# A change to a kernel

A Trainium2 kernel in raw Bass. Each change is traced through the code before it is run; then its result is given, and at the end why.

## The inputs

From the reference program:

~~~python
D_MODEL = 1024
BATCH = 1
SEQ = 256
DEPTH = 2
N_MIXERS = 4
ALPHA = (2 * DEPTH) ** 0.25
BETA = (8 * DEPTH) ** -0.25
LN_EPS = 1e-5
ML_HEADS = 4
ML_DV = D_MODEL // ML_HEADS
ML_DK = ML_DV // 2
ML_CHUNK = 64
ML_IN = 2 * ML_HEADS * ML_DK + 2 * D_MODEL + 4 * ML_HEADS
GLA_HEADS = 4
GLA_DK = D_MODEL // 2 // GLA_HEADS
GLA_DV = D_MODEL // GLA_HEADS
GLA_RANK = 16
GLA_TAU = 16.0
GLA_CHUNK = 32
GLA_IN = 2 * GLA_HEADS * GLA_DK + 2 * D_MODEL + 2 * GLA_RANK
LRU_WIDTH = D_MODEL
LRU_BLOCKS = 4
LRU_BW = LRU_WIDTH // LRU_BLOCKS
CONV_WIDTH = 4
LRU_C = 8.0
LRU_IN = 2 * LRU_WIDTH
MLA_HEADS = 8
MLA_NOPE = 128
MLA_ROPE = 64
MLA_DV = 128
MLA_Q_RANK = 384
MLA_KV_RANK = 256
MLA_IN = MLA_Q_RANK + MLA_KV_RANK + MLA_ROPE
ROPE_THETA = 10000.0
Q_BLOCK = 128
N_EXPERTS = 16
EXPERT_FF = 1024
CAPACITY_FACTOR = 2
N_MLSTM = (DEPTH - 0 + N_MIXERS - 1) // N_MIXERS
N_GLA = (DEPTH - 1 + N_MIXERS - 1) // N_MIXERS
N_LRU = (DEPTH - 2 + N_MIXERS - 1) // N_MIXERS
HEAD_DIM = 64
def setup_inputs(seed=0):
    out = dict(first_inputs(seed))
    for name, value in second_inputs(seed + 1).items():
        if name != "x":
            out[name + "_2"] = value
    for name, value in third_inputs(seed + 2).items():
        if name != "x":
            out[name + "_3"] = value
    return out
def setup_inputs(seed=0):
    import zlib
    import numpy as np
    out = dict(_drawn_inputs(seed))
    spreads = {}
    factors = {'mlstm_norm_g': 3.41,
     'gla_norm_g': 3.893,
     'l0_norm_g_2': 4.005,
     'l0_nsa_gate_b_2': 5.298,
     'l0_cmp_pe_k_2': 8.0,
     'mem_norm_g_2': 8.0,
     'pool_scale_3': 2.822,
     'c_w_in_3': 5.794,
     'c_w_out_3': 5.714,
     'rel_bias_3': 8.0,
     'final_norm_3': 2.789}
    for name, (base, spread) in spreads.items():
        noise = np.random.default_rng([zlib.crc32(name.encode()), seed]).standard_normal(out[name].shape)
        drawn = base * np.exp(spread * noise) if base else spread * noise
        out[name] = jnp.asarray(drawn.astype(out[name].dtype))
    for name, factor in factors.items():
        out[name] = (out[name] * factor).astype(out[name].dtype)
    return out
~~~

## The kernel

This version passes the check below. Parts that the changes do not touch are left out, as marked.

~~~python
import math
from contextlib import ExitStack, contextmanager
import numpy as np
import concourse.bass as bass
from concourse import mybir
F32 = mybir.dt.float32
F32R = mybir.dt.float32r
I32 = mybir.dt.int32
ALU = mybir.AluOpType
ACT = mybir.ActivationFunctionType
AX = mybir.AxisListType.X
P = 128
T = 256
TT = T // P
D = 1024
DC = D // P
BANK = 512
# ... lines 18 to 21 left out
HIGHS = 2 * (SLOTS - RING)
LEAD = HIGHS - 1
# ... lines 24 to 91 left out
class Machine:
# ... lines 93 to 114 left out
        self.xT_r = self.place("xT_halves", [P, DC, 2, T], F32R, self.at["xT"])
# ... lines 116 to 121 left out
        self.ps = ctx.enter_context(nc.psum_tensor("accumulators", [P, 8, BANK], F32))
# ... lines 123 to 126 left out
        self.block = None
# ... lines 128 to 131 left out
        self.late = None
        self.slot_loaded = [ctx.enter_context(nc.semaphore(f"slot{i}_loaded")) for i in range(SLOTS)]
        self.used = ctx.enter_context(nc.semaphore("weights_used"))
# ... lines 135 to 163 left out
    def add_unit(self, stream, u, parts, sizes):
        slots = range(RING) if sizes else range(SLOTS)
        slot = min(slots, key=lambda i: (self.free_at[i], i))
        after = self.free_at[slot]
# ... lines 168 to 170 left out
        for size in sizes:
            q = min(range(HIGHS), key=lambda i: (self.high_free[i], i))
            home = RING + q // 2
            piece = Piece(len(self.pieces), stream, u, at, size, q, max(self.high_free[q], self.free_at[home]))
# ... lines 175 to 190 left out
        after = max(self.free_at[slot:slot + 2])
# ... lines 192 to 213 left out
    def highs(self, act, end):
        while self.highs_made < min(end, len(self.pieces)):
            p = self.pieces[self.highs_made]
            if p.start == 0:
                p.stream.wait_loaded(act, p.unit)
            if p.after > 0:
                act.wait_ge(self.used, p.after)
            act.copy(p.high(), p.raw()).then_inc(self.high_ready, 1)
            self.highs_made += 1
# ... lines 223 to 264 left out
    def stage(self, title, *names, joined=False):
        mine, other = self.sets[self.turn], self.sets[1 - self.turn]
        self.turn = 1 - self.turn
        assert len(names) <= SET
        self.stages += 1
        if not joined:
            self.close()
            self.block = self.region.enter_context(self.nc.Block(f"{title}_s{self.stages}", no_gpsimd_drain=True))
            self.xT_made = None
        else:
            self.entries += 4
        entries, before = self.entries, self.stages - 1
        @self.block.gpsimd
        def _(pool):
            if joined:
                pool.wait_ge(self.entered, entries)
            pool.sem_clear(range(other[0].num, other[-1].num + 1))
            pool.sem_inc(self.cleared, 1)
        if joined:
            @self.block.sync
            def _(sp):
                sp.wait_ge(self.cleared, before)
                sp.sem_inc(self.entered, 1)
            @self.block.tensor
            def _(pe):
                pe.wait_ge(self.cleared, before)
            @self.block.scalar
            def _(act):
                act.wait_ge(self.cleared, before)
                act.sem_inc(self.entered, 1)
            @self.block.vector
            def _(dve):
                dve.wait_ge(self.cleared, before)
                dve.sem_inc(self.entered, 1)
        yield self.block, {n: mine[i] for i, n in enumerate(names)}
# ... lines 300 to 310 left out
        self.n, self.stream, self.unit, self.start, self.size, self.buffer, self.after = n, stream, unit, start, size, buffer, after
# ... lines 312 to 319 left out
class Stream:
# ... lines 321 to 342 left out
    def wait_used(self, eng, u):
        eng.wait_ge(self.m.used, self.end[u])
    def piece(self, i):
        return self.pieces[0][0].n + i
# ... lines 347 to 402 left out
def three(pe, out, left, right, start, stop, **kw):
    for i, (a, b) in enumerate(PASSES):
        last = pe.matmul(out, left[a], right[b], start=(start and i == 0), stop=(stop and i == 2), **kw)
    return last
# ... lines 407 to 413 left out
def bview(ap, axis, n):
    u = ap.unsqueeze(axis)
    shape = list(u.shape)
    shape[axis] = n
    return u.to_broadcast(shape)
class RmsTail:
# ... lines 420 to 451 left out
    def residual(self, dve, s, acc, add, last, t, h):
# ... lines 453 to 457 left out
        dve.scalar_tensor_tensor(self.half(t, h), acc(t, h), by, self.half(t, h), ALU.mult, ALU.add).then_inc(s["residual"], 1)
    def warm_root(self, act, s):
        act.activation(self.warm, self.m.const("ones")[:, 0:1], ACT.Sqrt).then_inc(s["warmed"], 1)
    def scalar(self, act, s):
# ... lines 462 to 469 left out
        def high(t, c):
            act.wait_ge(s["turned"], (DC * t + c) // 2 + 1)
            act.activation(self.m.xT_r[:, c, 0, t * P:(t + 1) * P], self.turn(t, c), ACT.Copy, scale=gain[:, c:c + 1]).then_inc(s["scalar_moved"], 1)
# ... lines 473 to 498 left out
    def vector(self, dve, s, acc, add, last):
# ... lines 500 to 522 left out
        def low(t, c):
            dve.wait_ge(s["scalar_moved"], (DC * t + c) // 2 * 2 + 2)
            dve.scalar_tensor_tensor(self.m.xT_r[:, c, 1, t * P:(t + 1) * P], self.turn(t, c), gain[:, c:c + 1],
                                     self.m.xT_r[:, c, 0, t * P:(t + 1) * P].bitcast(F32), ALU.mult, ALU.subtract).then_inc(s["vector_moved"], 1)
# ... lines 527 to 551 left out
class LateTail(RmsTail):
# ... lines 553 to 555 left out
        self.rows_of = m.work[:, 2048:2304]
    def pair(self, c):
        bank = ((4, 5, 6, 7) if self.bank == 4 else (4, 5, 2, 3))[c // 2]
# ... lines 559 to 574 left out
    def spread(self, pe, spread):
# ... lines 576 to 579 left out
        last.then_inc(spread, 1)
        pe.sem_inc(m.entered, 1)
        m.late = None
    def moved(self, dve, spread, spread_moved):
        dve.wait_ge(spread, 1)
        dve.tensor_copy(self.rows_of, self.m.ps[:, 6, 0:T]).then_inc(spread_moved, 1)
        dve.wait_ge(spread_moved, 1)
    def scalar(self, act, s):
# ... lines 588 to 594 left out
        def high(c):
            act.wait_ge(s["turned"], c // 2 + 1)
            act.activation(self.m.xT_r[:, c, 0, :], self.pair(c), ACT.Copy, scale=gain[:, c:c + 1]).then_inc(s["scalar_moved"], 1)
# ... lines 598 to 620 left out
    def vector(self, dve, s, acc, add, last):
# ... lines 622 to 624 left out
        def low(c):
            dve.wait_ge(s["scalar_moved"], c // 2 * 2 + 2)
            dve.scalar_tensor_tensor(self.m.xT_r[:, c, 1, :], self.pair(c), gain[:, c:c + 1],
                                     self.m.xT_r[:, c, 0, :].bitcast(F32), ALU.mult, ALU.subtract).then_inc(s["vector_moved"], 1)
# ... lines 629 to 639 left out
        self.m.late = self
# ... lines 641 to 665 left out
class LnTail:
# ... lines 667 to 761 left out
    def normed(self, dve, s, residual):
# ... lines 763 to 765 left out
        def piece(t, h):
            residual(t, h).then_inc(s["residual"], 1)
# ... lines 768 to 810 left out
class Out:
    def __init__(self, m, stream, chunks, lhs, tail, bank=0, hidden=None):
        self.m, self.stream, self.chunks, self.lhs, self.tail, self.bank, self.hidden = m, stream, chunks, lhs, tail, bank, hidden
        tail.bank = (bank + 4) % 8
# ... lines 815 to 820 left out
    def product(self, pe, i, t, h, last=False):
# ... lines 822 to 847 left out
    def highs(self, act, i):
        self.m.highs(act, self.stream.piece(i))
# ... lines 850 to 855 left out
    def vector(self, dve, s, add=1.0):
# ... lines 857 to 860 left out
        self.m, self.stream, self.chunks, self.tail = m, stream, chunks, tail
# ... lines 862 to 915 left out
def mlstm(m, in_stream, out_stream, tail):
# ... lines 917 to 940 left out
    spread = m.ps[:, 5, :].rearrange("p (d t) -> p d t", d=2)
# ... lines 942 to 956 left out
    joined = JoinedOut(m, out_stream, DC, lambda c, t: [x[:, t * P:(t + 1) * P] for x in chunk(c)], tail)
    with m.stage("mlstm", *proj.names, *joined.names, "exp_in", "exp_out", "gates_ready", "rows_turned", "m_ready", "em_ready", "back_turned",
# ... lines 959 to 962 left out
        def _(sp):
# ... lines 964 to 966 left out
            joined.sync(sp, s, lambda eng: eng.wait_ge(s["sums_ready"], 2 * H))
        @block.tensor
        def _(pe):
# ... lines 970 to 1002 left out
            def sums(h, d):
# ... lines 1004 to 1008 left out
                else:
                    pe.wait_ge(s["scaled"], 2 * h + 2)
# ... lines 1011 to 1063 left out
        def _(act):
            def exponentials(h):
                act.wait_ge(s["limited"], 2 * h + 2)
                W = Wt[h % 2]
                act.activation(W[:, 0, 0, :], spread[:, 0, P:T], ACT.Exp, scale=-1.0, bias=cols[:, 0, h, 0, 0:1]).then_inc(s["exp_done"], 1)
                act.activation(W[:, 1, 2, :], spread[:, 1, 0:P], ACT.Exp, scale=-1.0, bias=cols[:, 0, h, 1, 1:2]).then_inc(s["exp_done"], 1)
# ... lines 1070 to 1073 left out
            def scale(h):
                act.wait_ge(s["factors"], 2 * h + 1)
                for t in range(TT):
                    act.activation(h_acc[h][:, t, :], out(t), ACT.Copy, scale=dc[h][:, 0, t:t + 1]).then_inc(s["scaled"], 1)
# ... lines 1078 to 1084 left out
            def between(u, k):
# ... lines 1086 to 1097 left out
                if at == (3, 0):
                    act.wait_ge(s["columns_turned"], 1)
                    for i in range(tiles):
                        _, turned_to, places = m.column_tile(i)
                        act.copy(places, turned_to).then_inc(s["columns_moved"], 1)
# ... lines 1103 to 1125 left out
        def _(dve):
# ... lines 1127 to 1152 left out
            def combine(h):
                acc = h_acc[h]
                dve.wait_ge(s["scaled"], 2 * h + 2)
# ... lines 1156 to 1163 left out
            def normal(h):
                dve.wait_ge(s["std_ready"], h + 1)
                link(dve.reciprocal(rstd[h], rstd[h]))
                for t in range(TT):
                    acc = h_acc[h][:, t, :]
                    link(dve.tensor_scalar(acc, acc, mv[h][:, 2 * t:2 * t + 1], rstd[h][:, t:t + 1], ALU.subtract, ALU.mult))
            def gate(h):
# ... lines 1171 to 1242 left out
def moe(m, stream, layer, tail, after_rows, under=None):
# ... lines 1244 to 1267 left out
    gate, up, down, turn = (bank_pair(k) for k in (0, 2, 4, 6))
# ... lines 1269 to 1275 left out
    with m.stage("moe", "max_ready", "exp_ready", "steps", "aff_ready", "aff_turned", "pos_ready", "pos_turned", "sel_ready", "selg_ready",
# ... lines 1277 to 1298 left out
        def _(pe):
# ... lines 1300 to 1360 left out
            for q in range(QUADS):
                for j in range(0, 3 * DC, 2):
# ... lines 1363 to 1393 left out
                    acc = (gate, up, down)[j // DC]
                    for c in range(4):
                        at = j % DC // 4 * 4 + c
                        for half in range(2):
                            for e in duo:
                                tokens = xin[:, at, q * P + e * CAP:q * P + (e + 1) * CAP] if j < 2 * DC else hT[:, at, e * CAP:(e + 1) * CAP]
                                last = pe.matmul(acc[e * CAP:(e + 1) * CAP, half * BANK:(half + 1) * BANK], tokens,
# ... lines 1401 to 1409 left out
        def _(act):
# ... lines 1411 to 1421 left out
            for t in range(TT):
                act.copy(m.x_permuted[:, t], m.x[:, t, :].rearrange("p (d c) -> p c d", c=DC)).then_inc(s["permuted"], 1)
            xin_first()
            xin_rest(0)
            for q in range(QUADS):
                stream.wait_used(act, STEP * (3 * q + 1) - 1)
                act.activation(sg, gate, ACT.Silu).then_inc(s["gate_done"], 1)
                if q == 0:
                    xin_rest(1)
                    act.wait_ge(s["scatter_turned"], 1)
                    act.copy(scatter[:, 2:4].rearrange("p q t -> p (q t)"), m.ps[:, 7, :]).then_inc(s["scatter_moved"], 1)
# ... lines 1433 to 1439 left out
                act.copy(out[:, 0:BANK], down[:, 0:BANK]).then_inc(s["scalar_half"], 1)
            tail.scalar(act, s)
            m.highs(act, stream_after(m, stream).piece(2))
        @block.vector
        def _(dve):
# ... lines 1445 to 1454 left out
            def chosen(t, e0, e1):
                link(dve.tensor_tensor(sel[:, t, e0:e1], bview(slot_no, 1, e1 - e0), bview(pos[:, t, e0:e1], 2, CAP), ALU.is_equal))
# ... lines 1457 to 1463 left out
            dve.tensor_tensor(aff, logits, bview(rmax, 2, E), ALU.subtract).then_inc(s["max_ready"], 1)
# ... lines 1465 to 1467 left out
            dve.tensor_tensor(aff, aff, bview(rsum, 2, E), ALU.mult).then_inc(s["aff_ready"], 1)
# ... lines 1469 to 1485 left out
            for t in range(TT):
                dve.tensor_tensor(selg[:, t], sel[:, t], bview(aff[:, t, :], 2, CAP), ALU.mult).then_inc(s["selg_ready"], 1)
# ... lines 1488 to 1514 left out
            m.lows(dve, stream_after(m, stream).piece(2))
# ... lines 1516 to 1521 left out
def gla(m, in_stream, out_stream, tail):
# ... lines 1523 to 1562 left out
    joined = JoinedOut(m, out_stream, DC, lambda c, t: [x[:, t * P:(t + 1) * P] for x in chunk(c)], tail)
    with m.stage("gla", *proj.names, *joined.names, "gate_w_scaled", "bias_ready", "gates_made", "sizes", "exp_out", "ln_out", "steps", "sums_ready",
# ... lines 1565 to 1567 left out
        def _(sp):
            in_stream.fill(sp, in_stream.n)
            joined.sync(sp, s, lambda eng: eng.wait_ge(s["out_ready"], H))
        @block.tensor
        def _(pe):
# ... lines 1573 to 1641 left out
            joined.tensor(pe, s, before, lambda: moved(3))
        @block.scalar
        def _(act):
# ... lines 1645 to 1669 left out
            def keep(h):
                act.wait_ge(s["out_ready"], h + 1)
                act.copy(h_acc[h], out).then_inc(s["kept"], 1)
# ... lines 1673 to 1712 left out
            for u in range(n):
                for k in range(4):
                    proj.highs(act, u, k)
# ... lines 1716 to 1719 left out
            joined.scalar(act, s)
        @block.vector
        def _(dve):
# ... lines 1723 to 1743 left out
            def weigh(h):
# ... lines 1745 to 1747 left out
                for d in range(2):
                    keep = m.const("keep_fwd" if d == 0 else "keep_bwd")
                    dve.scalar_tensor_tensor(Wf[h % 2][:, d, 0:2, :], scores(d)[:, 0:2, :], DK ** -0.5, bview(keep, 1, 2), ALU.mult, ALU.mult).then_inc(s["weights_ready"], 1)
# ... lines 1751 to 1759 left out
            def normal(h):
                dve.wait_ge(s["std_ready"], h + 1)
                link(dve.reciprocal(rstd[h], rstd[h]))
                for t in range(TT):
                    acc = h_acc[h][:, t, :]
                    link(dve.tensor_scalar(acc, acc, mv[h][:, 2 * t:2 * t + 1], rstd[h][:, t:t + 1], ALU.subtract, ALU.mult))
            def gate(h):
# ... lines 1767 to 1774 left out
            def between(u, k):
# ... lines 1776 to 1789 left out
                if at == (6, 0):
                    gate(0)
                    gate(1)
# ... lines 1793 to 1811 left out
            gate(2)
            gate(3)
            rest(2)
            rest(3)
            joined.vector(dve, s)
# ... lines 1817 to 1821 left out
def rms_turned(m, src, gain, rows, eps=1e-6):
    gcol = m.columns[gain]
    scaled = m.work[:, 0:2 * D].rearrange("p (t n) -> p t n", t=TT)
# ... lines 1825 to 1830 left out
    with m.stage("rms_turned", "row_steps", "rows_ready", "squares", "mean_ready", "std_ready", "scaled", "steps", "turned", "vector_moved",
                 "scalar_moved") as (block, s):
        @block.scalar
        def _(act):
# ... lines 1835 to 1840 left out
            act.activation(scaled[:, 1, :], src[:, 1, :], ACT.Copy, scale=ss[:, 1:2]).then_inc(s["scaled"], 1)
            for c in range(DC):
                act.wait_ge(s["turned"], c // 2 * 2 + 2)
                act.activation(m.xT_r[:, c, 0, :], half(c), ACT.Copy, scale=gcol[:, c:c + 1]).then_inc(s["scalar_moved"], 1)
        @block.vector
        def _(dve):
# ... lines 1847 to 1854 left out
            dve.tensor_scalar(scaled[:, 0, :], src[:, 0, :], ss[:, 0:1], None, ALU.mult).then_inc(s["steps"], 1)
            for c in range(DC):
                dve.wait_ge(s["scalar_moved"], c // 2 * 2 + 2)
                dve.scalar_tensor_tensor(m.xT_r[:, c, 1, :], half(c), gcol[:, c:c + 1], m.xT_r[:, c, 0, :].bitcast(F32), ALU.mult,
                                         ALU.subtract).then_inc(s["vector_moved"], 1)
        @block.tensor
        def _(pe):
            pe.wait_ge(s["steps"], 2)
            pe.wait_ge(s["scaled"], 1)
            for c in range(DC):
                for t in range(TT):
                    last = pe.transpose(half(c)[:, t * P:(t + 1) * P], scaled[:, t, c * P:(c + 1) * P], ident)
# ... lines 1867 to 1872 left out
class MemoryUnder:
    names = ("memory_loaded", "positions_loaded", "piece_loaded", "squares", "mean_ready", "root_ready", "scaled", "memory_turned", "memory_moved",
# ... lines 1875 to 1877 left out
    def __init__(self, m, a, rows, tiles):
# ... lines 1879 to 1885 left out
        self.late, self.early = w[:, 1024:2048], w[:, 5120:6144]
# ... lines 1887 to 1922 left out
    def tensor(self, pe, s, q, j):
# ... lines 1924 to 1928 left out
        if q == 0 and j in (18, 20):
            if j == 18:
                pe.wait_ge(s["scaled"], TT)
# ... lines 1932 to 1942 left out
        if q in (1, 2) and j in self.STEPS:
# ... lines 1944 to 1949 left out
            for c in range(2):
                x, first, last_one = memT[:, 2 * i + c, :], i == 0 and c == 0, i == 3 and c == 1
                for b in range(2):
                    pe.matmul(m.ps[:, 0, b * T:(b + 1) * T], w[:, c, b * P:(b + 1) * P], x, start=(first and b == 0), stop=last_one, skip_group_check=True)
                for t in range(TT):
                    last = pe.matmul(m.ps[:, 1, t * T:(t + 1) * T], x[:, t * P:(t + 1) * P], w[:, c, T:2 * T], start=(first and t == 0), stop=last_one,
                                     skip_group_check=True)
            last.then_inc(s["piece_used"], 1)
    def scalar(self, act, s, q):
# ... lines 1959 to 1970 left out
        if q in (1, 2):
            act.wait_ge(s["piece_used"], 4 * q)
            act.copy(self.early if q == 1 else self.late, m.ps[:, 0:2, :].rearrange("p b n -> p (b n)")).then_inc(s["kept"], 1)
        if q == 3:
# ... lines 1975 to 1978 left out
            act.copy(self.kept, self.late).then_inc(s["passed_on"], 1)
    def normed(self, dve, s):
# ... lines 1981 to 1985 left out
        for t in range(TT):
            dve.tensor_scalar(self.mem[:, t, :], self.mem[:, t, :], self.ss[:, t:t + 1], None, ALU.mult).then_inc(s["scaled"], 1)
# ... lines 1988 to 1996 left out
    def angles(self, dve, s):
# ... lines 1998 to 2006 left out
        for part in (TURN, TURN_LOW, TURN_LAST):
            link(dve.scalar_tensor_tensor(sin, k, -part, sin, ALU.mult, ALU.add))
# ... lines 2009 to 2014 left out
class Projection:
    SCALAR = ("plain", "silu", "turned", "half_silu", "row_silu", "row_sigmoid", "index", "head_rows", "low_rank")
    VECTOR = ("plain", "swapped", "paired", "index", "gates", "head_rows", "scaled")
# ... lines 2018 to 2031 left out
    def highs(self, act, u, k):
        self.m.highs(act, self.stream.at(u, 2 * k).n + 1 + LEAD)
    def lows(self, dve, u, k):
        self.m.lows(dve, self.stream.at(u, 2 * k).n + 1 + LEAD)
    def quarter(self, pe, s, u, k):
# ... lines 2037 to 2041 left out
        for c in (2 * k, 2 * k + 1):
# ... lines 2043 to 2047 left out
            x = [m.xT_r[:, c, k, :] for k in range(2)]
            def turned(i):
                return three(pe, self.block(u, i), [y[:, i * P:(i + 1) * P] for y in w], x, first and i % 2 == 0, last_one, skip_group_check=True)
            def plain(t, out, a, n, alone=True):
                return three(pe, out, [y[:, t * P:(t + 1) * P] for y in x], [y[:, a:a + n] for y in w], first and (alone or t == 0), last_one,
                             skip_group_check=True)
# ... lines 2054 to 2056 left out
            elif kind in ("gates", "low_rank"):
                last = three(pe, self.banks(u)[0:self.width(u), 0, 0:T], w, x, first, last_one)
# ... lines 2059 to 2073 left out
    def leave_scalar(self, act, s, u):
        kind, z = self.kinds[u], self.places[u]
        if kind in ("paired", "gates", "scaled"):
# ... lines 2077 to 2080 left out
        if kind == "swapped":
            act.copy(z.rearrange("p i t -> p (i t)"), flat).then_inc(s["raw"], 1)
        elif kind == "head_rows":
            act.copy(z[:, 0], banks[:, 0, :].rearrange("p (h n) -> p h n", h=2)).then_inc(s["scalar_freed"], 1)
        elif kind == "low_rank":
            act.copy(z, banks[0:self.width(u), 0, 0:T]).then_inc(s["scalar_freed"], 1)
        elif kind == "turned":
            act.copy(z.rearrange("p i t -> p (i t)"), flat).then_inc(s["scalar_freed"], 1)
        elif kind == "index":
            act.copy(z[0], banks[:, 0, 0:T]).then_inc(s["scalar_freed"], 1)
        elif kind == "plain":
            act.copy(z[:, 0, :], banks[:, 0, 0:self.width(u)]).then_inc(s["scalar_freed"], 1)
# ... lines 2093 to 2096 left out
        else:
            act.copy(z[:, 0:2, :].rearrange("p i t -> p (i t)"), banks[:, 0, :]).then_inc(s["scalar_freed"], 1)
            act.activation(z[:, 2:4, :].rearrange("p i t -> p (i t)"), banks[:, 1, :], ACT.Silu).then_inc(s["scalar_freed"], 1)
    def leave_vector(self, dve, s, u, link):
# ... lines 2101 to 2104 left out
        elif kind == "scaled":
            self.stream.wait_done(dve, u)
            dve.tensor_tensor(z, banks.rearrange("p b (i t) -> p (b i) t", i=2), bview(self.cos, 1, 4), ALU.mult).then_inc(s["vector_freed"], 1)
# ... lines 2108 to 2116 left out
        elif kind == "swapped":
            for h in range(2):
# ... lines 2119 to 2121 left out
                link(dve.tensor_tensor(t, turned, bview(self.sin[rows], 1, 2), ALU.mult))
                if h == 1:
                    dve.sem_inc(s["vector_freed"], 1)
                link(dve.tensor_tensor(zz, zz, bview(self.cos[rows], 1, 2), ALU.mult))
                link(dve.tensor_tensor(zz, zz, t, ALU.add))
            dve.sem_inc(s["rotated"], 1)
        elif kind == "paired":
# ... lines 2129 to 2132 left out
            c, sn = bview(self.cos, 1, 2), bview(self.sin, 1, 2)
# ... lines 2134 to 2141 left out
class Pair:
    def __init__(self, q, k, v, rows, gate, high, low, causal=True, out=((6, 384), (7, 384)), own=None, compressed=None):
        self.q, self.k, self.v, self.rows, self.gate, self.high, self.low = q, k, v, rows, gate, high, low
# ... lines 2145 to 2153 left out
class Heads:
# ... lines 2155 to 2180 left out
    def limit(self, dve, s, i, link):
# ... lines 2182 to 2187 left out
        if u.causal:
            link(dve.scalar_tensor_tensor(L, m.ps[:, 4:6, 0:n], -self.scale, bview(m.const("neg_rows"), 1, 2), ALU.mult, ALU.subtract))
# ... lines 2190 to 2218 left out
    def weigh(self, dve, s, i, link):
# ... lines 2220 to 2232 left out
        if u.compressed:
            dve.tensor_tensor(self.cs[p], self.cs[p], bview(sums[:, 0:2], 2, NCMP), ALU.mult).then_inc(s["weights"], 1)
# ... lines 2235 to 2255 left out
    def move_scalar(self, act, s, i):
        n = self.units[i].length()
        act.wait_ge(s["weights_turned"], i + 1)
        act.copy(self.PT[:, 1, 0:n], self.m.ps[:, 7, 0:n]).then_inc(s["scalar_turned"], 1)
    def answer(self, pe, s, i):
# ... lines 2261 to 2263 left out
        joined = u.rows[0] == u.rows[1]
        for t in range(TT):
            bank, col = u.out[t]
            for k in u.parts(t):
                a = u.at(t, k)
                for b in range(2):
                    last = pe.matmul(m.ps[u.rows[b], bank, col:col + P], u.v(b, k), self.PT[:, b, a * P:(a + 1) * P],
                                     start=(k == 0 and not (joined and b == 1)), stop=(k == u.parts(t)[-1] and not joined), skip_group_check=True)
            if joined:
                rows = slice(32 * t, 32 * t + NCMP)
                last = pe.matmul(m.ps[u.rows[0], bank, col:col + P], u.compressed[1][rows, :], self.ct[rows, :], start=False, stop=True,
                                 skip_group_check=True)
        last.then_inc(s["summed"], 1)
    def sums_out(self, u):
        rows = self.out_rows(u)
        (bank, col), (other, _) = u.out
        if other != bank:
            return self.m.ps[rows, bank:bank + 2, col:col + P]
        return self.m.ps[rows, bank, col:col + T].rearrange("p (t n) -> p t n", t=TT)
    def out_rows(self, u):
        return u.rows[0] if u.rows[0] == u.rows[1] else slice(None)
    def gate(self, dve, s, i):
        u = self.units[i]
        dve.wait_ge(s["summed"], i + 1)
        g = u.gate[self.out_rows(u)].rearrange("p (t n) -> p t n", t=TT)
        dve.tensor_tensor(g, self.sums_out(u), g, ALU.mult).then_inc(s["gated"], 1)
    def high(self, act, s, i):
# ... lines 2291 to 2293 left out
        act.copy(u.high[rows], u.gate[rows]).then_inc(s["high"], 1)
    def low(self, dve, s, i):
# ... lines 2296 to 2298 left out
        dve.tensor_tensor(u.low[rows], u.gate[rows], u.high[rows].bitcast(F32), ALU.subtract).then_inc(s["low"], 1)
# ... lines 2300 to 2313 left out
def even_layer(m, in_stream, out_stream, a, kvm, cos, sin, tiles_stored):
# ... lines 2315 to 2327 left out
    constant, hidden, keys = m.small[:, 74:75], m.small[:, 76:106], m.small[:, 108:123]
# ... lines 2329 to 2355 left out
    tail = RmsTail(m, w[:, 0:256], "l1_norm_g")
# ... lines 2357 to 2360 left out
    with m.stage("even", *proj.names, *heads.names, *tail.names, "pe_turned", "pe_moved", "hidden", "constant_ready", "hidden_ready", "made", "keys_ready",
# ... lines 2362 to 2370 left out
        def _(pe):
            def compress(k):
                for l in range(16 * k, 16 * k + 16):
                    for b in range(2):
                        rows = slice(b * HD, (b + 1) * HD)
                        pe.matmul(m.ps[rows, 7, 0:2 * NCMP].rearrange("p (g n) -> p g n", g=2), w1[rows, l, :],
                                  tokens[rows, :, l:l + 16 * NCMP - 15:16], start=(l == 0), stop=(l == 31), skip_group_check=True)
                        last = pe.matmul(m.ps[rows, 7, 32:33], w1[rows, l, :], pe_columns[rows, l:l + 1], start=False,
                                         stop=(l == 31), skip_group_check=True)
                if k == 1:
                    last.then_inc(s["hidden"], 1)
            def keys_made():
                pe.wait_ge(s["hidden_ready"], 1)
                for g in range(2):
                    pe.matmul(m.ps[g * HD:(g + 1) * HD, 6, 0:NCMP], w2[0:HD, :], hidden[0:HD, g * NCMP:(g + 1) * NCMP], start=True, stop=True)
                    for t in range(TT):
                        last = pe.matmul(m.ps[32 * t:32 * t + NCMP, 6, P + g * HD:P + (g + 1) * HD], hidden[HD:P, g * NCMP:(g + 1) * NCMP],
# ... lines 2388 to 2443 left out
        def _(act):
            def between(u, k):
                if k == 0 and u > 0:
                    proj.leave_scalar(act, s, u - 1)
                if u == 1 and k == 3:
                    act.wait_ge(s["pe_turned"], 1)
                    act.copy(pe_columns, m.ps[:, 6, 0:32]).then_inc(s["pe_moved"], 1)
                if u == 3 and k == 0:
                    act.wait_ge(s["constant_ready"], 1)
                    act.activation(hidden, m.ps[:, 7, 0:2 * NCMP], ACT.Silu, bias=constant).then_inc(s["hidden_ready"], 1)
# ... lines 2454 to 2464 left out
            for u in range(n):
                for k in range(4):
                    proj.highs(act, u, k)
                    between(u, k)
            proj.leave_scalar(act, s, n - 1)
            for i in range(early, apart):
                out.highs(act, 6 + 2 * (i - early))
# ... lines 2472 to 2480 left out
        def _(dve):
            rotary = chain(dve, s["rotary_steps"])
            link = chain(dve, s["head_steps"])
            def between(u, k):
                if u > 0 and k == (1 if proj.kinds[u - 1] == "swapped" else 0):
                    proj.leave_vector(dve, s, u - 1, rotary)
                if u == 3 and k == 0:
                    dve.wait_ge(s["hidden"], 1)
# ... lines 2489 to 2492 left out
                    dve.tensor_tensor(gates, gates, bview(gate_bias, 1, TT), ALU.add).then_inc(s["biased"], 1)
# ... lines 2494 to 2506 left out
                if u >= first:
# ... lines 2508 to 2511 left out
                    else:
# ... lines 2513 to 2517 left out
                        heads.gate(dve, s, i)
# ... lines 2519 to 2524 left out
            for i in range(early, apart):
# ... lines 2526 to 2533 left out
                heads.gate(dve, s, i)
# ... lines 2535 to 2538 left out
            heads.gate(dve, s, apart)
# ... lines 2540 to 2545 left out
def odd_layer(m, in_stream, out_stream, a, kvm, cos, sin):
    H = RET_HEADS
    ar, w = m.arena, m.work
    RQ, RK, RV, RZ, EQ_EZ = (0, 7), (1, 8), (2, 3, 9, 10), (4, 5, 11, 12), 6
# ... lines 2550 to 2564 left out
    v, gate = ([rows(u) for u in us] for us in (RV, RZ))
    high = [blocks(u, m.arena_r) for u in RZ]
    low = [blocks(u, m.arena_r) for u in RQ[:1] + RK[:1] + RQ[1:] + RK[1:]]
# ... lines 2568 to 2571 left out
    tail = LateTail(m, w[:, 0:256], "ffn1_norm_0", a["final_norm_g_2"], w[:, 5120:6144])
    product = Out(m, out_stream, len(chunks), lambda c, t: [x[:, t * P:(t + 1) * P] for x in chunks[c]], tail)
    with m.stage("odd", *proj.names, *heads.names, *("out_" + n for n in tail.names), "decay_loaded", "ret_scores", "decayed", "out_ready", "var_ready", "std_ready", "shift_ready",
                 "normed", "gated_rows", "turned", "high_moved", "low_moved", joined=True) as (block, s):
# ... lines 2576 to 2655 left out
        def _(act):
# ... lines 2657 to 2663 left out
            def moved(h, r):
                act.wait_ge(s["turned"], 2 * h + r + 1)
                act.copy(high[h][:, 2 * r:2 * r + 2, :].rearrange("p c t -> p (c t)"), m.ps[:, 7, :]).then_inc(s["high_moved"], 1)
# ... lines 2667 to 2679 left out
            for u in range(n):
                for k in range(4):
                    proj.highs(act, u, k)
                    between(u, k)
            proj.leave_scalar(act, s, n - 1)
            product.highs(act, 6)
# ... lines 2686 to 2689 left out
        def _(dve):
# ... lines 2691 to 2709 left out
            def gated_rows(h):
                dve.wait_ge(s["normed"], 2 * h + 2)
                dve.wait_ge(s["scalar_freed"], proj.scalar_count[RZ[h]])
                dve.tensor_tensor(v[h], v[h], gate[h], ALU.mult).then_inc(s["gated_rows"], 1)
# ... lines 2714 to 2717 left out
            def between(u, k):
                if k == 0 and u > 0:
                    proj.leave_vector(dve, s, u - 1, rotary)
                if (u, k) in ((3, 1), (4, 1), (9, 2), (10, 2)):
                    decayed({3: 0, 4: 1, 9: 2, 10: 3}[u])
                if (u, k) in ((3, 3), (4, 3), (10, 1), (11, 1)):
                    factors({3: 0, 4: 1, 10: 2, 11: 3}[u])
                if (u, k) in ((5, 1), (6, 1), (12, 1)):
                    gated_rows({5: 0, 6: 1, 12: 2}[u])
                if u in (5, 6, 12) and k >= 2:
                    low_moved({5: 0, 6: 1, 12: 2}[u], k - 2)
                if (u, k) in ((7, 1), (8, 1)):
                    heads.limit(dve, s, u - 7, link)
                if (u, k) in ((7, 2), (8, 2)):
                    heads.weigh(dve, s, u - 7, link)
                if (u, k) in ((7, 3), (8, 3)):
                    heads.move_vector(dve, s, u - 7, link)
                if (u, k) in ((8, 0), (9, 0)):
                    heads.gate(dve, s, u - 8)
                    heads.low(dve, s, u - 8)
            for u in range(n):
                for k in range(4):
                    proj.lows(dve, u, k)
                    between(u, k)
            gated_rows(3)
            product.lows(dve, 6)
            for r in range(2):
                low_moved(3, r)
            product.vector(dve, own)
def second_block(m, q, a, under):
    kvm = [x.rearrange("p (i t) -> p i t", i=4) for x in (under.kept, under.early)]
    rms_turned(m, m.x, "l0_norm_g", m.norm_rows[1])
    even_layer(m, next(q), next(q), a, kvm[0], *under.attn, under.store_tiles)
    odd_layer(m, next(q), next(q), a, kvm[1], *under.ret)
def ffn(m, gu_stream, down_stream, tail):
    hT = m.arena_r[:, 0:2 * FFC * T].rearrange("p (k c t) -> p k c t", k=2, c=FFC)
    gate, prod = (m.work[:, a:a + 2 * BANK].rearrange("p (j n) -> p j n", j=2) for a in (0, 2 * BANK))
    gs, ds = gu_stream, down_stream
    n = D_FF // T
    out = Out(m, ds, FFC, lambda c, t: [hT[:, k, c, t * P:(t + 1) * P] for k in range(2)], tail, 4)
# ... lines 2758 to 2764 stand in the diff
            tail.sync(sp, s)
            ds.fill(sp, ds.n)
            tail.store(sp, s)
        @block.tensor
# ... lines 2769 to 2781 stand in the diff
                            p.wait(pe)
                        if u == 0 and part == 0:
# ... lines 2784 to 2791 stand in the diff
                        late.spread(pe, s["spread"])
# ... lines 2793 to 2798 stand in the diff
            tail.tensor(pe, s)
        @block.scalar
        def _(act):
            def rounded(u):
                act.wait_ge(s["hidden"], u + 1)
# ... lines 2804 to 2813 stand in the diff
        @block.vector
        def _(dve):
            def rest(u):
                dve.wait_ge(s["hidden_high"], u + 1)
                dve.tensor_tensor(half(1, u), prod[:, u % 2, :], half(0, u).bitcast(F32), ALU.subtract).then_inc(s["hidden_low"], 1)
            for u in range(n):
# ... lines 2820 to 2834 stand in the diff
            out.vector(dve, s, late.halved)
def pool_conv(m, in_stream, out_stream, a, tail):
    C = 4
    ar, w = m.arena, m.work
    uT = ar[:, 3072:6144].rearrange("p (c t) -> p c t", c=12)
    late = m.late
    proj = Projection(m, in_stream, ("scaled", "scaled", "scaled"), [uT[:, C * u:C * u + C, :] for u in range(3)], late.rows_of)
    with m.stage("pool_conv_in", *proj.names, "spread", "spread_moved", joined=True) as (block, s):
        @block.sync
        def _(sp):
            in_stream.fill(sp, in_stream.n)
        @block.tensor
        def _(pe):
            for u in range(3):
                for k in range(4):
                    proj.quarter(pe, s, u, k)
                if u == 0:
                    late.spread(pe, s["spread"])
        @block.scalar
        def _(act):
            for u in range(3):
                for k in range(4):
                    proj.highs(act, u, k)
        @block.vector
        def _(dve):
            for u in range(3):
                for k in range(4):
                    proj.lows(dve, u, k)
                    if u > 0 and k == 0:
                        if u == 1:
                            late.moved(dve, s["spread"], s["spread_moved"])
                        proj.leave_vector(dve, s, u - 1, None)
            proj.leave_vector(dve, s, 2, None)
    yT = ar[:, 6144:8192].rearrange("p (c t) -> p c t", c=DC)
    high = m.arena_r[:, 3072:5120].rearrange("p (c t) -> p c t", c=DC)
    low = m.arena_r[:, 6144:8192].rearrange("p (c t) -> p c t", c=DC)
    dm = ar[:, 8192:9216].rearrange("p (c t) -> p c t", c=C)
    pw = ar[:, 9216:9728].rearrange("p (c d) -> p c d", c=C)
    PAD = CONV_K - 1
    zp = ar[:, 9728:9728 + C * (T + PAD)].rearrange("p (c t) -> p c t", c=C)
    acc = ar[:, 10880:11904].rearrange("p (c t) -> p c t", c=C)
# ... lines 2876 to 2887 left out
    with m.stage("pool_conv", "weights_loaded", "cw_turned", "means_ready", "pooled", "sig_out", "conv_done", "acc_turned", "eps_added",
# ... lines 2889 to 2899 left out
        def _(dve):
# ... lines 2901 to 2918 left out
            for k in range(CONV_K):
                for c in range(VC):
                    if k == 0:
                        dve.tensor_scalar(acc[:, c, :], zp[:, c, 0:T], cw[:, c, 0:1], cb[:, c:c + 1], ALU.mult,
                                          ALU.add).then_inc(s["taps"], 1)
                    else:
                        dve.wait_ge(s["taps"], (k - 1) * VC + c + 1)
                        dve.scalar_tensor_tensor(acc[:, c, :], zp[:, c, k:k + T], cw[:, c, k:k + 1], acc[:, c, :],
                                                 ALU.mult, ALU.add).then_inc(s["taps"], 1)
            for c in range(VC, C):
                dve.wait_ge(s["diagonal_used"], (c - VC + 1) * CONV_K)
                dve.tensor_scalar(acc[:, c, :], m.ps[:, c, 0:T], cb[:, c:c + 1], None, ALU.add).then_inc(s["taps"], 1)
# ... lines 2931 to 2942 left out
        def _(pe):
# ... lines 2944 to 2957 left out
            for t in range(TT):
                for c in range(C):
                    last = pe.transpose(m.ps[:, 4 + t, c * P:(c + 1) * P], acc[:, c, t * P:(t + 1) * P], ident)
# ... lines 2961 to 2968 left out
        def _(act):
# ... lines 2970 to 2981 left out
            for c in range(0, DC, 2):
# ... lines 2983 to 2986 left out
                act.copy(high[:, c:c + 2, :], yT[:, c:c + 2, :]).then_inc(s["high_ready"], 1)
# ... lines 2988 to 2990 left out
class SelectedHeads(Heads):
# ... lines 2992 to 3002 left out
    def limit(self, dve, s, i, link):
# ... lines 3004 to 3011 left out
        link(dve.tensor_tensor(L, L, bview(self.neg, 1, 2), ALU.subtract))
# ... lines 3013 to 3016 left out
    def high(self, act, s, i):
        u = self.units[i]
        act.wait_ge(s["summed"], i + 1)
        act.copy(u.high.rearrange("p (t n) -> p t n", t=TT), self.sums_out(u)).then_inc(s["high"], 1)
    def low(self, dve, s, i):
        u = self.units[i]
        high, low = (x.rearrange("p (t n) -> p t n", t=TT) for x in (u.high, u.low))
# ... lines 3024 to 3026 left out
def selected_attention(m, in_stream, out_stream, tiles, tail):
# ... lines 3028 to 3056 left out
    with m.stage("selected", *proj.names, *heads.names, *("out_" + n for n in tail.names), "index_scores", "relu_out", "index_steps", "index_used", "chosen", joined=True) as (block, s):
# ... lines 3058 to 3127 left out
        def _(act):
# ... lines 3129 to 3152 left out
            for u in range(n):
                for k in range(4):
                    proj.highs(act, u, k)
                    between(u, k)
            proj.leave_scalar(act, s, n - 1)
            for i in range(early, len(units)):
                out.highs(act, min(6 + 2 * (i - early), len(units)))
# ... lines 3160 to 3229 left out
def third_block(m, q, a, rows, tiles, out):
    scratch = m.work[:, 4096:4352]
    for layer in range(DEPTH):
        ffn(m, next(q), next(q), (LateTail if layer == 0 else RmsTail)(m, scratch, f"mix_norm_{layer}"))
        tail = LateTail(m, scratch, f"ffn2_norm_{layer}")
# ... lines 3235 to 3238 left out
        if layer + 1 < DEPTH:
            ffn(m, next(q), next(q), LateTail(m, scratch, f"ffn1_norm_{layer + 1}"))
        else:
            ffn(m, next(q), next(q), RmsTail(m, scratch, None, a["final_norm_3"], m.work[:, 4864:5888], out))
# ... lines 3243 to 3281 left out
def begin(m, x, gate_b):
# ... lines 3283 to 3285 left out
    def place(k, t, c):
        return m.xT_r[:, c:c + 2, k, t * P:(t + 1) * P]
    with m.stage("begin", "first_rows", "last_rows", "ident_loaded", "turned", "high_moved", "low_moved", "router_zeroed") as (block, s):
# ... lines 3289 to 3313 left out
        def _(act):
            for t in range(TT):
                for c in range(0, DC, 2):
                    act.wait_ge(s["turned"], (DC * t + c) // 2 + 1)
                    act.copy(place(0, t, c), pair(t, c)).then_inc(s["high_moved"], 1)
            m.highs(act, 1)
# ... lines 3320 to 3332 left out
        tail = LnTail(m, layer, 0, norms[0] + (a["moe_router"][layer],), banks, "router")
# ... lines 3334 to 3337 left out
        after = LnTail(m, layer, 1, norms[1], ((0, 1, 4, 5), (2, 3, 6, 7)), "mixer" if layer == 0 else None,
                       m.work[:, 0:2048].rearrange("p (t c n) -> p t c n", t=TT, c=DC))
# ... lines 3340 to 3371 left out
~~~

## The check

Each version is built for the chip and then run in the instruction-level simulator with its race detector on. The run must end, and the outputs must be finite and agree with the reference within bounds. A version can fail by a data race, a semaphore race, a deadlock, NaN or inf, wrong values, a read of memory that it has not written, or a refusal by the build. The simulator fills memory that was never written with NaN and refuses most reads of bytes that still belong to an earlier tile. The race detector takes semaphore waits and drains, with what follows from them, as order. Queue order serves between TensorE's matmuls and transposes, except in the row-tile case below; on another engine it does not order a compute instruction's write after an earlier compute instruction's read, whatever the distance. It also counts as data races, when nothing orders them, two engines on one PSUM bank and 32-partition quadrant, reads included; two matmuls from different row tiles of one tiling mode into one bank and quadrant; and two Pool instructions in which different Q7 cores both read or both write the same 16 partitions, the cores being counted from each operand's start partition. A wait on an engine's compute instruction covers its earlier compute instructions. Most reads of SBUF or PSUM bytes last written under another tensor's name are refused, padding included.

## Change 1, to the kernel above

~~~diff
--- before.py
+++ after.py
@@ -2758,7 +2758,14 @@
     late = m.late
     def half(k, u):
         return hT[:, k, 2 * u:2 * u + 2, :].rearrange("p c t -> p (c t)")
-    with m.stage("ffn", "silu_out", "hidden", "hidden_high", "hidden_low", "scaled", "spread", "spread_moved", *tail.names, joined=True) as (block, s):
+    def bank(u, part, f):
+        return u % 2 * 4 + part * 2 + f
+    def sides(u, part):
+        acc = m.ps[:, bank(u, part, 0):bank(u, part, 0) + 2, :]
+        return acc[:, :, 0:T], acc[:, :, T:2 * T]
+    def two(x, u):
+        return x[:, u % 2, :].rearrange("p (f t) -> p f t", f=2)
+    with m.stage("ffn", "silu_out", "gate_copied", "gate_summed", "up_copied", "up_summed", "hidden", "hidden_high", "hidden_low", "scaled", "spread", "spread_moved", *tail.names, joined=True) as (block, s):
         @block.sync
         def _(sp):
             gs.fill(sp, gs.n)
@@ -2769,13 +2776,14 @@
         def _(pe):
             for u in range(n):
                 for part in range(2):
-                    acc = m.ps[:, u % 2 * 2 + part, :]
                     pieces = gs.pieces[2 * u + part]
                     if u >= 2:
                         if part == 0:
-                            pe.wait_ge(s["scaled"], u - 1)
+                            pe.wait_ge(s["gate_summed"], u - 1)
                         else:
-                            pe.wait_ge(s["hidden"], u - 1)
+                            pe.wait_ge(s["up_summed"], u - 1)
+                    if (u, part) == (1, 1):
+                        pe.wait_ge(s["spread_moved"], 1)
                     for c in range(DC):
                         p = pieces[c // 4]
                         if c % 4 == 0:
@@ -2784,8 +2792,10 @@
                             m.wait_xT(pe, c)
                         w = [x.rearrange("p (c n) -> p c n", c=4)[:, c % 4] for x in (p.high(), p.low())]
                         for f in range(2):
-                            last = three(pe, acc[:, f * T:(f + 1) * T], [x[:, f * P:(f + 1) * P] for x in w], [m.xT_r[:, c, k, :] for k in range(2)],
-                                         f == 0 and c == 0, c == DC - 1, skip_group_check=True)
+                            high, low = (x[:, f * P:(f + 1) * P] for x in w)
+                            acc = m.ps[:, bank(u, part, f), :]
+                            pe.matmul(acc, high, m.xT_r[:, c, :, :].rearrange("p k t -> p (k t)"), start=(c == 0), stop=False, skip_group_check=True)
+                            last = pe.matmul(acc[:, 0:T], low, m.xT_r[:, c, 0, :], start=False, stop=(c == DC - 1), skip_group_check=True)
                         if c % 4 == 3:
                             last.then_inc(m.used, 1)
                     if u == 0 and part == 0:
@@ -2793,6 +2803,7 @@
             def hidden(pe, u):
                 pe.wait_ge(s["hidden_low"], u + 1)
             out.hidden = hidden
+            pe.wait_ge(s["up_summed"], n - 1)
             for i in range(FFC - 2):
                 out.chunk(pe, i)
             out.finish(pe, s["answered"])
@@ -2804,10 +2815,21 @@
                 act.copy(half(0, u), prod[:, u % 2, :]).then_inc(s["hidden_high"], 1)
             for u in range(n):
                 m.highs(act, gs.piece(4 * u + 2 + LEAD))
+                gs.wait_used(act, 2 * u)
+                if u == 0:
+                    act.wait_ge(s["spread"], 1)
+                if u >= 2:
+                    act.wait_ge(s["hidden"], u - 1)
+                act.copy(two(gate, u), sides(u, 0)[0]).then_inc(s["gate_copied"], 1)
                 act.wait_ge(s["scaled"], u + 1)
                 act.activation(gate[:, u % 2, :], gate[:, u % 2, :], ACT.Silu).then_inc(s["silu_out"], 1)
                 if u > 0:
                     rounded(u - 1)
+                m.highs(act, gs.piece(4 * u + 4 + LEAD) - 1)
+                gs.wait_used(act, 2 * u + 1)
+                if u >= 2:
+                    act.wait_ge(s["hidden_low"], u - 1)
+                act.copy(two(prod, u), sides(u, 1)[0]).then_inc(s["up_copied"], 1)
             m.highs(act, gs.piece(4 * n - 1 + LEAD))
             rounded(n - 1)
             out.scalar(act, s)
@@ -2820,15 +2842,16 @@
                 m.lows(dve, gs.piece(4 * u + 2 + LEAD))
                 if u == 0:
                     late.moved(dve, s["spread"], s["spread_moved"])
-                gs.wait_used(dve, 2 * u)
-                dve.tensor_tensor(gate[:, u % 2, :].rearrange("p (j t) -> p j t", j=2), m.ps[:, u % 2 * 2, :].rearrange("p (j t) -> p j t", j=2),
-                                  bview(late.rows_of, 1, 2), ALU.mult).then_inc(s["scaled"], 1)
+                dve.wait_ge(s["gate_copied"], u + 1)
+                dve.tensor_tensor(two(gate, u), sides(u, 0)[1], two(gate, u), ALU.add).then_inc(s["gate_summed"], 1)
+                dve.wait_ge(s["gate_summed"], u + 1)
+                dve.tensor_tensor(two(gate, u), two(gate, u), bview(late.rows_of, 1, 2), ALU.mult).then_inc(s["scaled"], 1)
                 m.lows(dve, gs.piece(4 * u + 4 + LEAD) - 1)
-                gs.wait_used(dve, 2 * u + 1)
+                dve.wait_ge(s["up_copied"], u + 1)
+                dve.tensor_tensor(two(prod, u), sides(u, 1)[1], two(prod, u), ALU.add).then_inc(s["up_summed"], 1)
                 dve.wait_ge(s["silu_out"], u + 1)
-                if u >= 2:
-                    dve.wait_ge(s["hidden_low"], u - 1)
-                dve.tensor_tensor(prod[:, u % 2, :], gate[:, u % 2, :], m.ps[:, u % 2 * 2 + 1, :], ALU.mult).then_inc(s["hidden"], 1)
+                dve.wait_ge(s["up_summed"], u + 1)
+                dve.tensor_tensor(prod[:, u % 2, :], gate[:, u % 2, :], prod[:, u % 2, :], ALU.mult).then_inc(s["hidden"], 1)
                 if u > 0:
                     rest(u - 1)
             rest(n - 1)
~~~

### Trace

1. Hunks in order.
- Stage head: adds `bank(u, part, f) = u % 2 * 4 + part * 2 + f`, so even u takes banks 0-3 and odd u banks 4-7. Adds `sides` (columns 0:256 and 256:512 of two banks), `two` (a [P,2,256] view), and semaphores `gate_copied`, `gate_summed`, `up_copied`, `up_summed`.
- PE: reuse waits become `gate_summed` and `up_summed`, and (1,1) waits for `spread_moved`. One 512-column and one 256-column matmul replace three 256-column passes.
- PE before the down product: `up_summed >= n - 1`.
- Scalar: copies the first side of the gate into `gate` and of the up product into `prod`, and some `highs` move earlier.
- Vector: adds the second sides, scales the gate by rows, and multiplies SBUF by SBUF.

2. Arithmetic. The first matmul has `high` against `m.xT_r[:, c, :, :]`, [P,2,256] flattened to 512 columns, which is one full bank of fp32. It leaves wh·xh in 0:256 and wh·xl in 256:512. The second adds wl·xh in 0:256. The sum of the two sides is wh·xh + wh·xl + wl·xh, the usual three passes. `PASSES` itself is not printed, but `three` has three of them.

3. Written bits. `start=(c == 0)` is on the 512-column matmul, once for each bank, since f now picks its own bank. It clears and writes the whole bank; the low matmul then finds its bits set and adds. The Trainium skill's PSUM page makes a clear cover the 2 KiB bank, and no second group is open in it. The old `f == 0 and c == 0` is rightly gone. Columns 256:512 never get `stop=True`; that page gives `last_mm` no observable effect, and group checks are skipped on both calls.

4. Operands. Scalar reads [P,2,256] of PSUM and writes fp32 SBUF. Each Vector sum has one PSUM input and one SBUF input; the later multiplies have SBUF only. `bview(late.rows_of, 1, 2)` is [P,2,256], matching `two(gate, u)`. No shape differs.

5. Banks at u=0. (0,0) uses banks 0 and 1, the latter now opened as soon as xT chunk 0 is there; formerly bank 1 came at (0,1). Could a previous accumulator in bank 1 still be unread? The accumulator layout of `Out.product` is left out. The late tail puts chunks 0-3 in banks 4,5 for both placements, and with `Out` at bank 4 that needs the first two accumulators read early. `pool_conv_in` likewise follows a late tail with two-bank projections. Nothing printed shows a conflict, but this stays a residual risk.

6. (0,1) writes banks 2,3. The tail's pairs may lie in (4,5,2,3), yet (0,0) has already passed `m.wait_xT(pe, c)` for all eight chunks, so their reads are over. (1,0) writes banks 4,5, covered by the same waits. (1,1) writes banks 6,7; bank 6 holds the spread rows read by `late.moved`, and `pe.wait_ge(s["spread_moved"], 1)` comes first.

7. Bank reuse. At u=2 part 0 the wait is `gate_summed >= 1`. That Vector sum of u=0 itself waited `gate_copied >= 1`, so both readers of banks 0,1 are done. At u=3 it is 2, for banks 4,5. `up_summed` does the same for the other two banks. Scalar and Vector never share a bank at once: Vector waits for the copy each time, and Scalar waits `gs.wait_used(act, 2 * u)` or `2 * u + 1` before reading. PE is then on other banks.

8. SBUF reuse of `gate`. At u=2, Scalar overwrites gate[0]; the last reader is Vector's multiply of u=0, and Scalar waits `hidden >= 1`. That multiply had waited `silu_out >= 1`, so Scalar's own earlier access is covered too. At u=0 `spread` is awaited: `odd_layer` gives its late tail w[:, 0:256], inside `gate`, and the PE spread comes after the work of that tail.

9. SBUF reuse of `prod`. At u=2 the copy into prod[0] waits `hidden_low >= 1`. `rest(0)` waited `hidden_high >= 1`, so both the Scalar read in `rounded(0)` and the Vector read have ended. At u=1 prod[1] has no reader in this stage. The in-place multiply waits `up_summed >= u + 1`, and the in-place row scaling waits `gate_summed >= u + 1`. Those two same-engine dependences are closed.

10. Does the order deadlock? Trip 0: Scalar makes highs up to 2+LEAD, waits unit 0 and spread, then copies. Vector does lows, moved, sum, scaled. Scalar runs silu, highs to 3+LEAD, waits unit 1, copies. Vector adds, multiplies. Each stage of trip 0 has its input. With LEAD = HIGHS-1, the last high of the second call, piece 4u+2+LEAD, reuses about piece 4u+1, which `wait_used(2u)` has already seen used. Unit 2u+1 needs pieces to 4u+3, within 4u+2+LEAD. Trip 1: `rounded(0)` waits `hidden >= 1`, posted in Vector's trip 0; `rest(0)` follows `rounded(0)`. Trip 2: the wait on `hidden_low >= 1` was met by Vector at the end of trip 1. No cycle appears. The last trip makes highs to 4n-1+LEAD, so the call after the loop adds none.

11. The down product. `Out(..., tail, 4)` accumulates in banks 4-7. `up_summed >= n - 1` covers u ≤ n-2. If n is odd, u=n-1 (even) sits in banks 0-3 and u=n-2 was the last user of 4-7: exact. If n is even, u=n-1 sits in 4-7 and its reads would race. `D_FF` is left out. hT takes 2·FFC·256 = 1024·n columns of the arena, and other printed uses of the arena reach 11904, so n=11 (D_FF 2816) would sit naturally at 11264. A bound n-1 is just what an odd n needs. The printed lines do not decide it.

12. Tail banks after the down product are 0-3 onwards. The final chunks wait `hidden_low` for u=n-1 through `out.hidden`, which follows the up sum, so banks 0-3 are free by then.

13. Semaphore budget: four more names. `SET` is unseen; the `even` and `odd` stages name projection, head and tail sets plus many more, well over this list.

14. Weighing: every printed dependence closes. The riskiest access is the down product's write to banks 4-7, closed by `pe.wait_ge(s["up_summed"], n - 1)` when n is odd; next is bank 1 at chunk 0. The forecast is a pass, with a bank race as the alternative.

Verdict before the run: it passes the check (chance of passing: 77 in 100).

### Result

The version passed the check. It also gave the right result on a Trainium2 chip.

## Why change 1 passed

A near version failed with a data race:

~~~text
RaceCondition: Single-core race (core 0)
WRITE(work_54) without proper synchronization with prior op READ(work_54) which is PE instruction #5650, but this WRITE is only synchronized with PE instructions through #5648.
Prior Instruction I-11117 :  PE Matmult out=[dt.float32@accumulators_set+3200:[[4096, 128], [1, 128]]] in=[dt.float32@work_54_set+128:[[6144, 128], [1, 128]], dt.float32@constants_60_set+128:[[2195, 128], [1, 128]]] start_tensor_calc=True stop_tensor_calc=True tile_size=(128, 128) tile_position=(0, 0)  update:S[set0_9]++1
[cut]
~~~

From that version to this one:

~~~diff
--- before.py
+++ after.py
@@ -2817,4 +2817,6 @@
                 m.highs(act, gs.piece(4 * u + 2 + LEAD))
                 gs.wait_used(act, 2 * u)
+                if u == 0:
+                    act.wait_ge(s["spread"], 1)
                 if u >= 2:
                     act.wait_ge(s["hidden"], u - 1)
~~~

The easiest place to break is the first write of `gate`. That buffer is `m.work[:, 0:1024]`, and its u=0 half covers columns 0:512. `odd_layer` gives its `LateTail` the tile `w[:, 0:256]`.

Before the change, Vector wrote `gate` only after `late.moved`, whose `dve.wait_ge(spread, 1)` protected it. The change makes Scalar write it first, with `act.copy(two(gate, u), sides(u, 0)[0])`. Its `gs.wait_used(act, 2 * u)` covers only the gate matmuls, and PE issues `late.spread` after them. The line that keeps it right is `act.wait_ge(s["spread"], 1)` under `if u == 0:`.

The near version lacks exactly that wait. Its message names a PE matmul reading work columns 128:256 and writing accumulator offset 3200, which is bank 6, column 128. It increments `set0_9`, and index 9 in the stage's names is `spread`. The racing write was ordered only through PE #5648, while the read is #5650. The visible part does not name the writer; it is likely this Scalar copy.

The deciding rule, a write needs a wait that covers the last earlier reader on another engine, comes from the message. The page on the architecture agrees: engines run in parallel unless a semaphore orders them.

The trace in hindsight. The forecast was right. Step 8 decided it, matching the spread wait to `w[:, 0:256]` inside `gate`.

Step 12 is false in "Tail banks after the down product are 0-3 onwards": with `Out` at bank 4, `tail.bank` is 0, and `LateTail.pair` then takes `(4, 5, 2, 3)`.

Step 5 left bank 1 open on left-out lines, and the race detector's pass settles it for the simulator. Step 11 guessed n=11; the pass makes an odd n likely, without showing its value. Step 13 rested on the unseen `SET`, which the build accepted. Step 14 ranked the down product riskiest, while the near run shows the spread read.

To carry over. When the first write of a reused scratch buffer moves to another engine, list the waits the old writer passed beforehand and check that the new writer's wait covers the last read of the previous contents, not merely earlier instructions of that reader's engine.
